# A change to a kernel

A Trainium2 kernel in raw Bass. Each change is traced through the code before it is run; then its result is given, and at the end why.

## The inputs

From the reference program:

~~~python
D_MODEL = 1024
BATCH = 1
SEQ = 256
DEPTH = 1
HEAD_DIM = 64
N_HEADS_MOBA = 8
N_HEADS_SB = 8
W_MOBA = N_HEADS_MOBA * HEAD_DIM
W_SB = N_HEADS_SB * HEAD_DIM
MOBA_BLOCK = 256
MOBA_TOPK = 3
Q_CHUNK = 128
PEER_HEADS = 8
PEER_NKEYS = 128
PEER_N_EXPERTS = PEER_NKEYS * PEER_NKEYS
PEER_QDIM = 256
PEER_HALF = PEER_QDIM // 2
PEER_TOPK = 16
PEER_TOK_CHUNK = 128
RMS_EPS = 1e-6
IN_SPLITS = [W_MOBA, W_MOBA, W_MOBA, W_SB, W_SB, W_SB, D_MODEL, D_MODEL]
IN_WIDTH = sum(IN_SPLITS)
DEPTH_2 = 2
GRID_W = 64
CTX_LEN = 256
N_MIXERS = 3
FFN_HIDDEN = -(-8 * D_MODEL // (3 * 256)) * 256
CONV_WIDTH = 3
MLA_HEADS = D_MODEL // 64
MLA_Q_LORA = 3 * D_MODEL // 4
MLA_KV_LORA = D_MODEL // 4
MLA_NOPE = 64
MLA_ROPE = 32
MLA_V = 64
DIFF_HEADS = 8
DIFF_HEAD_DIM = D_MODEL // (2 * DIFF_HEADS)
ROPE_THETA = 10000.0
NORM_EPS = 1e-6
Q_BLOCK = 128
_drawn_inputs = setup_inputs
def setup_inputs(seed=0):
    out = dict(first_inputs(seed))
    for name, value in second_inputs(seed + 1).items():
        if name != "x":
            out[name + "_2"] = value
    return out
def setup_inputs(seed=0):
    import zlib
    import numpy as np
    out = dict(_drawn_inputs(seed))
    spreads = {}
    factors = {'norm1_g': 3.566,
     'norm2_g': 2.682,
     'final_norm_g': 4.859,
     'ctx_2': 4.269,
     'norm_mix_g_2': 4.061,
     'norm_ffn_g_2': 19.633,
     'conv_b_2': 32.649,
     'mla_q_norm_g_2': 31.418,
     'mla_kv_norm_g_2': 42.054,
     'mla_qn_nope_g_2': 41.968,
     'mla_qn_rope_g_2': 64.0,
     'mla_kn_nope_g_2': 51.268,
     'mla_kn_rope_g_2': 52.587}
    for name, (base, spread) in spreads.items():
        noise = np.random.default_rng([zlib.crc32(name.encode()), seed]).standard_normal(out[name].shape)
        drawn = base * np.exp(spread * noise) if base else spread * noise
        out[name] = jnp.asarray(drawn.astype(out[name].dtype))
    for name, factor in factors.items():
        out[name] = (out[name] * factor).astype(out[name].dtype)
    return out
~~~

## The kernel

This version passes the check below. Parts that the changes do not touch are left out, as marked.

~~~python
from contextlib import ExitStack
import numpy as np
import concourse.bass as bass
from concourse import mybir
P = 128
T = 256
D = 1024
KD = D // P
HID = 2816
KH = HID // P
HEADS = 8
DH = 64
# ... lines 13 to 19 left out
BANKS = 4
# ... lines 21 to 49 left out
EARLY = [("qkv", 0)]
for _s in range(1, FIRST):
    EARLY += [("qkv", _s)] + mod_turns(_s - 1)
for _s in range(HALVES + 3):
    EARLY += mod_turns(beat_mods(_s)[0])
    if _s in BEAT:
        EARLY.append(chunk_name(BEAT[_s]))
    EARLY += mod_turns(beat_mods(_s)[1])
    if _s >= 4 and _s % 2 == 0:
        EARLY.append(("pair", (_s - 4) // 2))
    if 2 <= _s < HALVES + 2:
        EARLY.append(("turn", _s - 2))
# ... lines 62 to 98 left out
PEER += [("peer_scores", _g) for _g in range(3, 8)]
MIXES = [("turn_ctx", _g) for _g in range(4)] + [("mix", 0), ("mixnorm_ctx", 0), ("mix", 1), ("mix", 2), ("mix", 3)]
CONV_OUTS = [("conv_out_lat", 0), ("mixnorm1_ctx", 0)] + [("conv_out_lat", _s) for _s in range(1, 4)]
# ... lines 102 to 108 stand in the diff
          + layer0("ctx", [("conv_in_ctx", 12, 12)])
          + layer0("lat", [("mixnorm_lat", 0, 1), ("conv_in_lat", 12, 12)])
          + [("mixnorm1_lat", 0, 1), ("mla_in", 5, 6),
             ("heads", 11, 0), ("kvq", 0, len(KVQ)),
             ("mla_attention", 0, len(MATT)), ("mla_out", 4, 4), ("ffnnorm1", 0, 1), ("up_1", 22, 22),
             ("down_1", 11, 4), ("turn_out", 0, 4)])
CHUNK = firsts([(n, c) for n, c, _ in STAGES])
GROUP = firsts([(n, g) for n, _, g in STAGES])
PLACE = {x: GROUP["early"] + n for n, x in enumerate(EARLY)} | {x: GROUP["outs"] + n for n, x in enumerate(OUTS)} | {x: GROUP["peer"] + n for n, x in enumerate(PEER)}
# ... lines 118 to 122 left out
RUNS = [("qkv", 20), ("mix", 4), ("peer_q", 8), ("conv_in_lat", 12), ("up_lat", 33), ("up_1", 33)]
NORM_RUNS = ["qkv", "peer_q", "conv_in_lat", "up_lat", "up_1"]
RUN_OF = {"qkv": ("qkv", 0), "gates": ("qkv", 12), "mix": ("mix", 0), "peer_q": ("peer_q", 0), "conv_in_lat": ("conv_in_lat", 0), "up_lat": ("up_lat", 0), "down_lat": ("up_lat", 22),
          "up_1": ("up_1", 0), "down_1": ("up_1", 22)}
# ... lines 127 to 132 left out
SLOTS_P = 256
GROUPS_P = SLOTS_P // TOPK
# ... lines 135 to 142 left out
CTX_AT = ([("conv_in", _s, 4 * _s) for _s in range(12)] + [("convolve", _g, 44 + 2 * _g) for _g in range(4)]
          + [("conv_out", _s, 62 + 4 * _s) for _s in range(4)]
          + [("norm", 0, 90)] + [("up", _s, 98 + 4 * _s) for _s in range(8)]
# ... lines 146 to 152 stand in the diff
        return 4 * (s // 4), D
    if kind == "conv_out":
        return 0, D
    cols = UP_COLS[s // 8]
    return 8 * (s // 8) + s // 4 % 2 * (cols // WIDE), cols
# ... lines 158 to 164 stand in the diff
SEEN = [slice(0, P), slice(P, P + T)]
PACK = P + T
VROWS = firsts([("norm1", 8), ("norm2", 8), ("final", 8), ("mix", 16), ("ffn", 16), ("conv_k", 24),
                ("conv_b", 8), ("q_lat", 6), ("kv_lat", 2), ("c", 8), ("c_ctx", 8), ("qn", 1), ("qr", 1), ("kn", 1), ("kr", 1),
                ("end", 0)])
CCOLS = firsts([("ident", 128), ("ones", 256), ("mean", 128), ("mean_rope", 128), ("turn", 128), ("cos", T), ("sin", T),
                ("iota", 16), ("row", 4), ("eps", 1), ("eps2", 1), ("end", 0),
                ("dist", P + T), ("strict", P + T), ("all", 0)])
def constants():
    c = np.zeros((P, CCOLS["all"]), np.float32)
    def put(name, a):
        c[:a.shape[0], CCOLS[name]:CCOLS[name] + a.shape[1]] = a
    put("ident", np.eye(P))
    put("ones", np.ones((P, 256)))
    put("mean", np.kron(np.eye(2), np.full((NOPE, NOPE), 1.0 / NOPE)))
    put("mean_rope", np.kron(np.eye(4), np.full((ROPE, ROPE), 1.0 / ROPE)))
    axis, half = ROPE // 2, ROPE // 4
# ... lines 182 to 194 left out
    for tile in range(2):
# ... lines 196 to 198 left out
        c[:, CCOLS["dist"] + put_at:CCOLS["dist"] + put_at + s.size] = np.where(s <= q, q - s, BIG)
        c[:, CCOLS["strict"] + put_at:CCOLS["strict"] + put_at + s.size] = np.where(s < q, 0.0, -BIG)
    c[:, CCOLS["iota"]:CCOLS["iota"] + 16] = np.arange(16)
    r = np.arange(P)[:, None]
    put("row", np.concatenate([(r % 64 == 32 * half + np.arange(2)[None, :]) for half in range(2)], axis=1).astype(np.float32))
    c[:, CCOLS["eps"]] = EPS
    c[:, CCOLS["eps2"]] = EPS * EPS
    return c
def program(nc, w, consts_dram, out_dram):
    with ExitStack() as ctx:
        def sb(name, shape, dt=F32):
            return ctx.enter_context(nc.sbuf_tensor(name, shape, dt))
        def sem(name):
            return ctx.enter_context(nc.semaphore(name))
        bank = [ctx.enter_context(nc.psum_tensor(f"bank{b}", [P, 512], F32)) for b in range(BANKS)]
# ... lines 214 to 219 left out
        consts = sb("consts", [P, CCOLS["end"]])
# ... lines 221 to 225 left out
        h_lat = sb("h_lat", [P, KD, T])
# ... lines 227 to 268 left out
        x_tok = view(more, 9472, 2, D)
        ctx_tok = view(big, 0, 2, D)
        masks = view(more, 13824, 2 * PACK)
        vrows = view(more, 13568, P)
# ... lines 273 to 293 left out
        vbuf = [view(more, D * j, D) for j in (6, 7, 0, 1, 8, 9, 10, 11)]
# ... lines 295 to 301 left out
        w_hi = [over(f"high_weights{b}", [P, SLOT], more_at + 4 * SLOT * ((b - CHUNK["conv_in_lat"]) % SLOTS))
# ... lines 303 to 328 left out
        out_tok = view(big, 0, 2, D)
        ident = consts[:, CCOLS["ident"]:CCOLS["ident"] + P]
        ones = consts[:, CCOLS["ones"]:CCOLS["ones"] + 256]
        mean = consts[:, CCOLS["mean"]:CCOLS["mean"] + P]
        mean_rope = consts[:, CCOLS["mean_rope"]:CCOLS["mean_rope"] + P]
        turn = consts[:, CCOLS["turn"]:CCOLS["turn"] + P]
        cos = consts[:, CCOLS["cos"]:CCOLS["cos"] + T]
        sin = consts[:, CCOLS["sin"]:CCOLS["sin"] + T]
        dist = masks[:, 0:PACK]
        strict = masks[:, PACK:2 * PACK]
        iota = consts[:, CCOLS["iota"]:CCOLS["iota"] + 16]
        eps = consts[:, CCOLS["eps"]:CCOLS["eps"] + 1]
        eps2 = consts[:, CCOLS["eps2"]:CCOLS["eps2"] + 1]
        sum_halves = consts[:, CCOLS["row"]:CCOLS["row"] + 4]
# ... lines 343 to 349 stand in the diff
        s_keys = sem("keys_landed")
        w_landed = [sem(f"weights_landed{s}") for s in range(SLOTS)]
        w_free = [sem(f"weights_free{s}") for s in range(SLOTS)]
        full = [sem(f"bank_full{b}") for b in range(BANKS)]
# ... lines 354 to 420 left out
        s_out = sem("out_stored")
# ... lines 422 to 433 left out
        def bank_of(stage, s):
            return group(stage, s) % BANKS
# ... lines 436 to 441 left out
        def wait_full(eng, stage, s, i=0):
            g = group(stage, s)
            eng.wait_ge(full[g % BANKS], i + (g // BANKS + 1))
        def wait_free(eng, stage, s, i=0):
            g = group(stage, s)
            eng.wait_ge(free[g % BANKS], i + (g // BANKS + 1))
# ... lines 448 to 453 left out
        def wait_emptied(eng, stage, s, i=0):
            g = group(stage, s)
            eng.wait_ge(free[g % BANKS], i + (g // BANKS + 2))
# ... lines 457 to 465 left out
        def wait_all_emptied(eng, stage, n):
            for s in range(max(0, n - BANKS), n):
                wait_emptied(eng, stage, s)
# ... lines 469 to 478 left out
        def _(sp):
            def load(stage, s, i, src, shape):
                wait_slot(sp, stage, s, i)
                b = slot_of(stage, s)
                n = shape[0] * shape[1]
                sp.dma_start(ring[b][:, 0:n].rearrange("p (k n) -> p k n", k=shape[0]), src)\
                    .then_inc(w_landed[b], 16)
            def load_wide(stage, m, n, kt=KD, cols=WIDE, first=0):
                mv = m.rearrange("(k p) n -> p k n", p=P)
                for j, s, i in steps(sp, 0, n):
                    load(stage, s, i, mv[:, :, bass.ds(j * cols + first, cols)], (kt, cols))
            def load_deep(stage, m, n):
                mv = m.rearrange("(k p) n -> p k n", p=P)
                load(stage, 0, 0, mv[:, 0:2, :], (2, D))
                for j, s, i in steps(sp, 1, n - 2):
                    load(stage, s, i, mv[:, bass.ds(j * 2, 2), :], (2, D))
                load(stage, n - 1, 0, mv[:, 2 * n - 2:2 * n, :], (2, D))
# ... lines 496 to 499 left out
            def load_context():
                for j in range(3):
                    load_columns("conv_in_ctx", 4 * j, w["conv_w_in_2"][0], D * j, D)
                load_columns("conv_out_ctx", 0, w["conv_w_out_2"][0], 0, D)
                for j in range(3):
                    load_columns("up_ctx", 8 * j, w["ffn_w_gate_2"][0], D * j, UP_COLS[j])
                    load_columns("up_ctx", 8 * j + 4, w["ffn_w_up_2"][0], D * j, UP_COLS[j])
                load_deep("down_ctx", w["ffn_w_down_2"][0], 11)
            def load_ffn(up, down, layer):
                gv = w["ffn_w_gate_2"][layer].rearrange("(k p) n -> p k n", p=P)
                uv = w["ffn_w_up_2"][layer].rearrange("(k p) n -> p k n", p=P)
                for j, s, i in steps(sp, 0, 11, 2):
# ... lines 512 to 514 left out
            def load_layer0(s, first):
# ... lines 516 to 518 left out
                sp.wait_ge(v_landed[(SLOTS_P - 1) % VBUFS], 16 * ((SLOTS_P - 1) // VBUFS + 1))
                for j, c, i in steps(sp, 2, 10):
                    load(first, c, i, mv[:, :, bass.ds(j * WIDE, WIDE)], (KD, WIDE))
                load_wide(f"conv_out_{s}", w["conv_w_out_2"][0], 4)
# ... lines 523 to 530 stand in the diff
            for s in range(SLOTS, 12):
                if s == 6:
                    sp.dma_start(masks, consts_dram[:, CCOLS["end"]:CCOLS["all"]]).then_inc(s_masks, 16)
                load("qkv", s, 0, wi[:, :, s * WIDE:(s + 1) * WIDE], (KD, WIDE))
            load_wide("gates", w["w_in"][0], 8, first=12 * WIDE)
            for stage, key in (("out_moba", "w_out_moba"), ("out_sb", "w_out_sb")):
                mv = w[key][0].rearrange("(k p) n -> p k n", p=P)
                for s in range(2):
                    load(stage, s, 0, mv[:, :, s * 512:(s + 1) * 512], (4, 512))
            wait_emptied(sp, "pair", HALVES // 2 - 1)
            sp.dma_start(ctx_tok, w["ctx_2"][0].rearrange("(a p) d -> p a d", p=P)).then_inc(s_context, 16)
            load_wide("mix", w["w_mix_out"][0], 4)
            sp.dma_start(keys, w["peer_sub_keys"][0].rearrange("h b n c -> n (h b) c")).then_inc(s_keys, 16)
            load_wide("peer_q", w["peer_w_q"][0], 8)
            load_context()
            load_layer0("lat", "conv_in_lat")
# ... lines 547 to 556 left out
            for s in range(8):
                load("heads", 2 + s, 0, mv[:, :, 2 * QH * s:2 * QH * (s + 1)], (6, 2 * QH))
            s, pairs = KV_CHUNKS[2]
# ... lines 560 to 569 stand in the diff
                if j == 1:
                    pool.wait_ge(s_sq_free, 1)
                if j >= 3:
# ... lines 573 to 575 left out
                at = D * (quad % (MOD_QUADS // 2))
                nc.gpsimd.dma_start(mod_w[j % 3], mv[:, 2 * part:2 * part + 2, at:at + D]).then_inc(m_landed[j % 3], 16)
# ... lines 578 to 598 left out
            for n in range(SLOTS_P):
                fetch_v(n)
                if n + UBUFS < SLOTS_P:
# ... lines 602 to 609 left out
            for half in range(2):
                rows = slice(64 - 64 * half, 128 - 64 * half)
                nc.gpsimd.tensor_copy(kcat[rows, half::2, :], kpe[rows, :].unsqueeze(1).to_broadcast([64, MH // 2, 2 * T]))\
# ... lines 613 to 615 left out
        def _(pe):
            def product(stage, rhs, kt, i, s, cols=WIDE, width=T, group=None):
# ... lines 618 to 628 left out
                mm.then_inc(full[bank_of(stage, g)], 1)
# ... lines 630 to 635 left out
            def turns(stage, g, pieces):
                wait_free(pe, stage, g)
                b = bank[bank_of(stage, g)]
                for col, src in pieces:
                    n, m = src.shape[0], src.shape[1]
                    mm = nc.tensor.transpose(b[0:m, col:col + n], src, ident[0:n, 0:n])
                mm.then_inc(full[bank_of(stage, g)], 1)
            def norm(stage):
# ... lines 644 to 648 left out
                mm.then_inc(full[bank_of(stage, 0)], 1)
            def norm_stream(stage):
                wait_free(pe, stage, 0)
                b = bank[bank_of(stage, 0)]
                for g in range(4):
                    pe.wait_ge(s_bank_sq, 4 * STREAMS.index(stage) + g + 1)
                    for k in (2 * g, 2 * g + 1):
                        mm = nc.tensor.matmul(b[:, 0:T], ones[:, 0:P], sq[:, k, :], start=(k == 0), stop=(k == KD - 1))
                mm.then_inc(full[bank_of(stage, 0)], 1)
            def three(out, hi, lo, b, cut, start, stop, high=None, **more_args):
                high = w_hi[b] if high is None else high
# ... lines 660 to 663 left out
            def product_split(stage, i, s, n=None):
# ... lines 665 to 678 left out
                mm.then_inc(full[bank_of(stage, s)], 1)
            def first_pair(stage, n):
# ... lines 681 to 686 left out
                for k in range(KD):
                    pe.wait_ge(s_x_lo, KD * n + k + 1)
                    for c in range(2):
# ... lines 690 to 697 left out
                        if k == KD - 1:
                            mm.then_inc(full[bank_of(stage, c)], 1)
            def down_chunk_split(stage, j, s, i, first, last, banks=range(4)):
                _, _, slot, count = split_of(stage, s)
                pe.wait_ge(w_split[slot], i + count)
                for k in range(2):
                    for m in range(2 * banks[0], 2 * banks[-1] + 2):
# ... lines 705 to 712 left out
                        if last and k == 1 and m % 2 == 1:
                            mm.then_inc(full[b], 1)
# ... lines 715 to 732 left out
            def down_chunk(stage, j, s, i, first, last):
                wait_weights(pe, stage, s, i)
                wt = ring[slot_of(stage, s)].rearrange("p (k n) -> p k n", k=2)
                for k in range(2):
                    for m in range(KD):
                        b = bank_of(stage, m // 2)
                        mm = nc.tensor.matmul(
                            bank[b][:, (m % 2) * T:(m % 2) * T + T], wt[:, k, m * P:(m + 1) * P],
# ... lines 741 to 745 left out
                        if last and k == 1 and m % 2 == 1:
                            mm.then_inc(full[b], 1)
# ... lines 748 to 759 left out
            def mod_turn(quad):
# ... lines 761 to 763 left out
                for m in range(4):
                    mm = nc.tensor.matmul(bank[b][:, 0:16].rearrange("p (h m s) -> p m h s", h=2, m=4)[:, m],
                                          mrow[:, quad % 2, m * P:(m + 1) * P], sum_halves, start=True, stop=True)
                mm.then_inc(full[b], 1)
            def lat(k):
                return nlat[:, k, :]
            def con(k):
                return ncon[:, k, :]
            def turn_tokens(stage, src):
# ... lines 773 to 784 stand in the diff
                    return
                _, _, slot, count = split_of("qkv", s)
                pe.wait_ge(w_split[slot], count)
                wait_free(pe, "qkv", s)
                high, low = (a[slot].rearrange("p (k n) -> p k n", k=KD) for a in (w_hi, w_lo))
                for t in range(2):
                    out = bank[bank_of("qkv", s)][:, t * WIDE:(t + 1) * WIDE]
                    here = slice(t * P, (t + 1) * P)
                    for k in range(KD):
                        mm = nc.tensor.matmul(out, x_hi[:, k, here], high[:, k, :], start=(k == 0), stop=False)
                        if t == k == 0:
                            opens("qkv", s, mm)
                        nc.tensor.matmul(out, x_lo[:, k, here], high[:, k, :], start=False, stop=False)
                        mm = nc.tensor.matmul(out, x_hi[:, k, here], low[:, k, :], start=False, stop=(k == KD - 1))
                mm.then_inc(full[bank_of("qkv", s)], 1)
# ... lines 800 to 809 left out
            wait_emptied(pe, "qkv", 3)
            for s in range(HALVES + 3):
                if s < HALVES:
                    b, kind, h = s % 3, s // HEADS, s % HEADS
                    if s == HEADS:
                        wait_emptied(pe, "qkv", 9)
# ... lines 816 to 824 left out
                if s in BEAT:
                    stage, c = chunk_name(BEAT[s])
                    if stage == "qkv":
# ... lines 828 to 832 left out
                if s >= 4 and s % 2 == 0:
                    g = (s - 4) // 2
                    kind = 2 * g // HEADS
                    if 2 * g % HEADS == 0:
                        wait_emptied(pe, "qkv", 5 + 6 * kind)
# ... lines 838 to 845 left out
                    mm.then_inc(full[bank_of("pair", g)], 1)
# ... lines 847 to 855 left out
            for n, stage in enumerate(("out_moba", "out_sb")):
                for s in range(2):
                    wt = ring[slot_of(stage, s)].rearrange("p (k n) -> p k n", k=4)
                    wait_weights(pe, stage, s)
                    for g in range(2 * s, 2 * s + 2):
# ... lines 861 to 869 left out
                        mm.then_inc(full[bank_of(stage, g)], 1)
# ... lines 871 to 890 left out
            def peer_scores(g):
# ... lines 892 to 899 left out
                mm.then_inc(full[bank_of("peer_scores", g)], 1)
# ... lines 901 to 908 left out
            def deep_chunk(kind, s, rhs):
# ... lines 910 to 913 left out
                for k in range(2):
                    for m in range(cols // P):
# ... lines 916 to 924 left out
                        if s % 4 == 3 and k == 1 and m % 2 == 1:
                            mm.then_inc(full[b], 1)
# ... lines 927 to 988 left out
            mm.then_inc(full[bank_of("mixnorm_lat", 0)], 1)
# ... lines 990 to 1005 left out
            def latent_kv(m, half):
# ... lines 1007 to 1016 left out
                if half == 1:
                    mm.then_inc(full[bank_of("mla_in", m)], 1)
            def latent_kpe(half):
# ... lines 1020 to 1028 left out
                if half == 1:
                    mm.then_inc(full[bank_of("mla_in", 2)], 1)
# ... lines 1031 to 1058 left out
            def kv_pair(n):
# ... lines 1060 to 1072 left out
                mm.then_inc(full[bank_of("kv", 2 * n)], 1)
# ... lines 1074 to 1081 left out
                mm.then_inc(full[bank_of("kv", 2 * n + 1)], 1)
# ... lines 1083 to 1101 left out
            for i in range(QUADS):
# ... lines 1103 to 1114 left out
                mm.then_inc(full[bank_of("q", 2 * i + 1)], 1)
# ... lines 1116 to 1125 left out
                mm.then_inc(full[bank_of("q", 2 * i)], 1)
# ... lines 1127 to 1137 left out
            for s in range(MH + MLAG + 1):
# ... lines 1139 to 1150 left out
                if s >= MLAG + 2 and s % 2 == 0:
                    pair = (s - MLAG - 2) // 2
                    g = MATT.index(("pair", pair))
                    b = bank[bank_of("mla_attention", g)]
# ... lines 1155 to 1162 left out
                    mm.then_inc(full[bank_of("mla_attention", g)], 1)
                if 0 <= s - MLAG < MH:
                    n = s - MLAG
                    pe.wait_ge(s_prob_v, HEADS + n + 1)
                    for half in range(2):
                        turns("mla_attention", MATT.index(("turn", 2 * n + half)),
                              [(256 * a + 128 * t, mprob[n % 3][:, t, (2 * half + a) * P:(2 * half + a + 1) * P])
                               for a in range(2) for t in range(2)])
            wait_all_emptied(pe, "mla_attention", len(MATT))
# ... lines 1172 to 1180 stand in the diff
                act.sem_inc(free[b], 1)
            def start(dst, src):
                nc.scalar.dma_start(dst, src).then_inc(s_vectors, 16)
            for name, key, rows in (("norm1", "norm1_g", 8), ("norm2", "norm2_g", 8), ("mix", "norm_mix_g_2", 16),
# ... lines 1185 to 1188 left out
                start(vrows[a:a + rows, :], w[key].rearrange("l (k p) -> (l k) p", p=P))
            for name, key in (("final", "final_norm_g"), ("c_ctx", "c_ctx_2")):
                start(vrows[VROWS[name]:VROWS[name] + 8, :], w[key].rearrange("(k p) -> k p", p=P))
            start(vrows[VROWS["conv_k"]:VROWS["conv_k"] + 24, :],
                  w["conv_k_2"][0].rearrange("j (k p) -> (j k) p", p=P))
            start(brows[0:96, :], w["mod_b_2"].rearrange("l (k p) -> (l k) p", p=P))
# ... lines 1195 to 1202 stand in the diff
                src = bank[b][rows, cols]
                if len(dst.shape) == 3:
                    src = src.rearrange("p (a n) -> p a n", a=dst.shape[1])
                more_args = {} if bias is None else {"bias": bias}
                nc.scalar.activation(dst, src, func, scale=scale, **more_args).then_inc(free[b], 1)
            def leaves(stage, n, dst, per=2, **kw):
                for j, s, i in steps(act, 0, n):
                    where = bass.ds(j * per, per) if not isinstance(j, int) else slice(j * per, j * per + per)
                    leave(stage, s, dst[:, where, :], i, **kw)
            def squares(stage, g, ready):
                ready(act, g)
                here = slice(2 * g, 2 * g + 2)
                nc.scalar.activation(sq[:, here, :], h_lat[:, here, :], ACT.Square).then_inc(s_bank_sq, 1)
            def prepare_root():
                nc.scalar.activation(small_root[:, :], eps, ACT.Sqrt)
            def root(stage, d, width=T, rows=slice(0, P), slot=0):
                leave(stage, 0, std[rows, slot, 0:width], cols=slice(0, width), rows=rows,
                      func=ACT.Sqrt, scale=1.0 / d, bias=eps[rows, :])
            def high(stage, s, i=0):
                run, n, b, _ = split_of(stage, s)
                wait_weights(act, run, n, i)
                nc.scalar.activation(high_of(stage, s)[:, :], ring[b][:, :], ACT.Copy).then_inc(w_high[b], 1)
# ... lines 1225 to 1232 left out
            def gated(up, dn, n):
                for j, s, i in steps(act, 0, 11, 2):
                    high(up, 2 * s + 3, i)
                    high(up, 2 * s + 4, i)
                    act.wait_ge(s_hid, j + (11 * n + 1))
                    leave(up, 2 * s, hid_raw[:, s % 2], i, func=ACT.Silu)
# ... lines 1239 to 1248 stand in the diff
            wait_emptied(act, "vectors", 0)
            act.wait_ge(s_cvec, 1)
            for s, name in enumerate(("c", "c_ctx")):
# ... lines 1252 to 1261 left out
            def leave_modulation(quad):
                layer, m = quad // (MOD_QUADS // 2), 8 * (quad % (MOD_QUADS // 2))
                leave("mod_turn", quad, mod[:, layer, m:m + 8, :], cols=slice(0, 16))
            def leave_chunk(c):
                stage, s = chunk_name(c)
                kind, n = s // 6, s % 6
                if stage == "gates":
                    leave("gates", s, gate[:, 2 * s:2 * s + 2, :])
                elif n < 4:
                    leave("qkv", s, qk[:, 8 * kind + 2 * n:8 * kind + 2 * n + 2, :], scale=DH ** -0.5 if n < 2 else 1.0)
                else:
                    at = 512 * kind + 256 * (n - 4)
                    leave("qkv", s, vtok[:, :, at:at + 256])
            for s in range(FIRST):
                high("qkv", s + 3)
# ... lines 1277 to 1279 left out
            for s in range(HALVES + 3):
# ... lines 1281 to 1302 left out
                if s >= 4 and s % 2 == 0:
                    leave("pair", (s - 4) // 2, o_t[:, (s - 4) // 2, :], cols=slice(0, T))
                if 2 <= s < HALVES + 2:
                    leave("turn", s - 2, prob_t[(s - 2) % 2], cols=slice(0, PACK))
                if s in BEAT and BEAT[s] + 3 < 20:
                    high("qkv", BEAT[s] + 3)
# ... lines 1309 to 1312 left out
            for n in range(4):
                for j in LAST_MODS[n]:
                    mod_rows(j)
                if n < 3:
                    high("mix", n)
# ... lines 1318 to 1323 left out
            high("mix", 3)
            root("mixnorm_ctx", D)
            for g in range(4):
                squares("norm2", g, lambda eng, g: wait_emptied(eng, "mix", g))
                if g < 3:
                    high("peer_q", g)
            root("norm2", D)
            for g in range(4):
                leave("turn_keys", g, keys_t[:, 4 * g:4 * g + 4, :])
            high_input(1, None)
            def leave_x2():
                for g in range(2):
                    leave("turn_x2", g, x2_tok[:, 1, 512 * g:512 * g + 512])
            def scores(g):
                leave("peer_scores", g, score[:, g // 4, 4 * (g % 4):4 * (g % 4) + 4, :])
            for s in range(8):
                if s + 3 < 8:
                    high("peer_q", s + 3)
                leave("peer_q", s, pq[:, 2 * s:2 * s + 2, :])
                if s == 1:
# ... lines 1344 to 1351 stand in the diff
                    .then_inc(s_pexp, 1)
            def ctx_part(kind, s):
                if kind == "conv_in" and s % 4 == 3:
                    for g in range(s - 3, s + 1):
                        leave("conv_in_ctx", g, cproj[:, 2 * g:2 * g + 2, :])
                if kind == "norm":
                    root("ffnnorm_ctx", D)
                if kind == "up" and s % 8 == 3:
                    first, cols = deep_out("up", s)
# ... lines 1361 to 1366 stand in the diff
                lo = 4 * (quad % 4)
                nc.scalar.activation(gelus[:, lo:lo + 4], dots[:, lo:lo + 4], ACT.Gelu).then_inc(s_gelu, 1)
                if quad == P // 4 - 1:
                    nc.scalar.activation(wide[0][:, :], x2_tok[:, 1, :], ACT.Copy).then_inc(s_xtile, 1)
                act.wait_ge(s_wts, quad + 1)
                for n in range(4 * quad, 4 * quad + 4):
# ... lines 1373 to 1376 left out
                    nc.scalar.activation(diags[n % DIAGS], ident, ACT.Copy, scale=wts[:, n % 16:n % 16 + 1])\
# ... lines 1378 to 1380 left out
                if quad == SQUARE_FIRST // 4:
                    act.wait_ge(s_gfin, 1)
                    nc.scalar.activation(sq[:, :, 0:P], h_lat[:, :, 0:P], ACT.Square).then_inc(s_tile_sq, 1)
                if quad == SLOTS_P // 4 - 1:
# ... lines 1385 to 1390 left out
                for n in range(4 * quad - 4, 4 * quad if quad < SLOTS_P // 4 - 1 else SLOTS_P):
                    for kind, s in ctx_at(n):
                        ctx_part(kind, s)
                for s, n in enumerate(HIGH_AT):
                    if n == 4 * quad + 3:
                        act.wait_ge(s_group, GROUPS_P)
                        high("conv_in_lat", s)
            for c in range(2):
                act.wait_ge(s_padd, 1 + c)
                nc.scalar.activation(sq[:, 4 * c:4 * c + 4, P:2 * P], h_lat[:, 4 * c:4 * c + 4, P:2 * P], ACT.Square)\
# ... lines 1401 to 1403 left out
            nc.scalar.activation(std[:, 0, 0:T], bank[b][:, 0:T], ACT.Sqrt, scale=1.0 / D, bias=eps2)\
                .then_inc(s_final_root, 1)
            nc.scalar.activation(std[:, 1, 0:T], bank[b][:, T:2 * T], ACT.Sqrt, scale=1.0 / D, bias=eps)\
                .then_inc(free[b], 1)
            high_input(2, lambda k: mod[:, 0, k, 0:1])
            high("conv_in_lat", 2)
            for j, s, i in steps(act, 0, 8):
                high("conv_in_lat", s + 3, i)
                leave("conv_in_lat", s, some(cproj, j * 2, 2), i)
            high("conv_in_lat", 11)
            for s in range(8, 12):
                leave("conv_in_lat", s, cproj[:, 2 * s:2 * s + 2, :])
# ... lines 1416 to 1448 left out
            for s in range(3):
                square("mla_in", 3 + s, qlat_sq[:, 2 * s:2 * s + 2, :], QLAT ** -0.5, s_lat_sq)
                leave("mla_in", 3 + s, qlat[:, 2 * s:2 * s + 2, :])
# ... lines 1452 to 1454 left out
            def kv_pair(n):
# ... lines 1456 to 1460 left out
                leave("kv", 2 * n + 1, dst)
# ... lines 1462 to 1473 left out
            for s in range(MH + MLAG + 1):
# ... lines 1475 to 1481 left out
                if s >= MLAG + 2 and s % 2 == 0:
                    pair = (s - MLAG - 2) // 2
                    leave("mla_attention", MATT.index(("pair", pair)), o_mla[:, pair, :], cols=slice(0, T))
                if 0 <= s - MLAG < MH:
                    n = s - MLAG
                    for half in range(2):
                        leave("mla_attention", MATT.index(("turn", 2 * n + half)),
                              mprob_t[:, n % 2, 2 * half:2 * half + 2, :])
            prepare_root()
            for g in range(4):
                squares("ffnnorm1", g, lambda eng, g: wait_emptied(eng, "mla_out", g))
                if g < 3:
                    high("up_1", g)
            root("ffnnorm1", D)
# ... lines 1496 to 1502 stand in the diff
                v.sem_inc(sc_free[b], 1)
            for b in range(2):
                v.sem_inc(side_free[b], 1)
# ... lines 1506 to 1514 left out
            def spread_last(a, n):
                return a.unsqueeze(len(a.shape)).to_broadcast([*a.shape, n])
# ... lines 1517 to 1529 left out
            def low(stage, s, i=0):
                _, _, b, count = split_of(stage, s)
                v.wait_ge(w_high[b], i + count)
                tt(w_lo[b][:, :], ring[b][:, :], high_of(stage, s)[:, :].bitcast(F32), ALU.subtract)\
                    .then_inc(w_split[b], 1)
            def norm_split(n, stage, gain, shift=None, src=None):
# ... lines 1536 to 1541 left out
                for k in range(KD + 1):
                    if k < KD:
                        nc.vector.scalar_tensor_tensor(lat(k), h_lat[:, k, :], gain(k), rstd[:, 0, 0:T],
# ... lines 1545 to 1562 left out
            def hidden_split(up, dn, n):
                for j, s, i in steps(v, 0, 11, 2):
# ... lines 1565 to 1570 left out
                    tt(raw, raw, bank[b][:, :].rearrange("p (a t) -> p a t", a=2), ALU.mult).then_inc(free[b], 1)
# ... lines 1572 to 1597 left out
            def hidden_pair(k, gate_bank, up_bank):
# ... lines 1599 to 1602 left out
                tt(here, here, bank[b][:, :].rearrange("p (a t) -> p a t", a=2), ALU.mult).then_inc(free[b], 1)
# ... lines 1604 to 1625 left out
            for g in range(4):
                wait_emptied(v, "turn_x", g)
                here = slice(2 * g, 2 * g + 2)
                tt(sq[:, here, :], h_lat[:, here, :], h_lat[:, here, :], ALU.mult).then_inc(s_bank_sq, 1)
            low("qkv", 0)
            wait_emptied(v, "vectors", 0)
# ... lines 1632 to 1644 left out
            def front(n):
                b = c = n % 3
                v.wait_ge(sc_full[b], n // 3 + 1)
                scores = sbank[b][:, 0:PACK]
# ... lines 1649 to 1656 left out
                else:
                    if n - 3 >= HEADS:
                        v.wait_ge(s_prob_s, n - 3 - HEADS + 1)
                    tt(logit[:, c], scores, strict, ALU.add).then_inc(sc_free[b], 1)
# ... lines 1661 to 1691 left out
            for n, stage in enumerate(("out_moba", "out_sb")):
                v.wait_ge(s_gated, n + 1)
                for g in range(4):
# ... lines 1695 to 1697 left out
                    tt(here, here, bank[b][:, :].rearrange("p (a t) -> p a t", a=2), ALU.mult).then_inc(free[b], 1)
# ... lines 1699 to 1716 left out
            for g in range(4):
# ... lines 1718 to 1720 left out
                tt(here, here, bank[b][:, :].rearrange("p (a t) -> p a t", a=2), ALU.add).then_inc(free[b], 1)
# ... lines 1722 to 1729 left out
            def choose(g, at):
# ... lines 1731 to 1760 left out
                if at == 3:
# ... lines 1762 to 1765 left out
                    tt(shifted[:, g], best, best[:, 0:1].to_broadcast([P, TOPK]), ALU.subtract).then_inc(s_shift, 1)
# ... lines 1767 to 1794 left out
            def add_first_tile():
                for g in range(2):
# ... lines 1797 to 1799 left out
                    tt(here, here, bank[b][:, :].rearrange("p (k n) -> p k n", k=4), ALU.add).then_inc(free[b], 1)
# ... lines 1801 to 1830 left out
            for at in range(4):
                choose(0, at)
                if at < 3:
                    low("peer_q", 5 + at)
# ... lines 1835 to 1838 left out
            for n in range(SLOTS_P):
# ... lines 1840 to 1864 left out
                for s, at in enumerate(LOW_AT):
                    if n == at:
                        low("conv_in_lat", s)
            weigh(SLOTS_P // 4 - 1)
            for n in range(SLOTS_P - LATER, SLOTS_P):
                if by_vector(n) and n >= SLOTS_P - ADD_LATER:
# ... lines 1871 to 1876 stand in the diff
            norm_split(2, "mixnorm_lat", lambda k: gfin[:, 0, k:k + 1], lambda k: mod[:, 0, k, 0:1], std[:, 0, 0:T])
            wait_emptied(v, "mixnorm_lat", 0)
            settle(nc.vector.reciprocal(rstd[:, 1, 0:T], std[:, 1, 0:T]))
            for k in range(KD):
                last = nc.vector.scalar_tensor_tensor(h_lat[:, k, :], h_lat[:, k, :], vcol("final", k), rstd[:, 1, 0:T],
# ... lines 1882 to 1884 left out
            for j, s, i in steps(v, 0, 8):
                low("conv_in_lat", s + 3, i)
            low("conv_in_lat", 11)
            for s in range(8, 12):
                convolve_pair("lat", s)
            for g in range(4):
                residual_bank("conv_out_lat", 0, 0, h_lat, 0, g)
                if g == 0:
                    norm_ctx("mixnorm1_ctx", 1, 0)
                elif g < 3:
                    low("up_lat", g - 1)
# ... lines 1896 to 1898 left out
            residual("down_lat", 0, 1, h_lat, 0)
            wait_emptied(v, "mixnorm1_lat", 0)
            settle(nc.vector.reciprocal(rstd[:, 0, 0:T], std[:, 0, 0:T]))
            for k in range(KD):
                nc.vector.scalar_tensor_tensor(lat(k), h_lat[:, k, :], gmod[:, 1, 0, k, 0:1], rstd[:, 0, 0:T],
# ... lines 1904 to 1913 left out
            root = inverse_root("kv_ones")
            for k in range(2):
                b = bank_of("mla_in", k)
                scaled(kvlat[:, k, :], bank[b][:, :], vcol("kv_lat", k), root).then_inc(free[b], 1)
                wait_emptied(v, "mla_in", k)
                v.sem_inc(s_kvlat, 1)
            root = inverse_root("kpe_mean")
            b = bank_of("mla_in", 2)
            scaled(kpe, bank[b][:, :], vcol("kr", 0), root).then_inc(free[b], 1)
# ... lines 1923 to 1931 left out
            root = inverse_root("q_ones", T)
# ... lines 1933 to 1935 left out
            def kv_pair(n):
                root = inverse_root(("key_mean", n))
# ... lines 1938 to 1945 left out
            for i in range(QUADS):
                root = inverse_root(("nope_mean", i))
# ... lines 1948 to 1952 left out
                root = inverse_root(("rope_mean", i), T)
                b = bank_of("q", 2 * i + 1)
                here = roped[:, i % 2, :]
                scaled(here, bank[b][:, 0:T], vcol("qr", 0), root).then_inc(free[b], 1)
# ... lines 1957 to 1994 left out
def kernel(**inputs):
# ... lines 1996 to 2004 left out
    consts = nc.dram_tensor("in_consts_dram", arrays["in_consts_dram"].shape, F32, kind="ExternalInput").ap()
# ... lines 2006 to 2009 left out
~~~

## The check

Each version is built for the chip and then run in the instruction-level simulator with its race detector on. The run must end, and the outputs must be finite and agree with the reference within bounds. A version can fail by a data race, a semaphore race, a deadlock, NaN or inf, wrong values, a read of memory that it has not written, or a refusal by the build. The simulator fills memory that was never written with NaN and refuses most reads of bytes that still belong to an earlier tile.

## Change 1, to the kernel above

~~~diff
--- before.py
+++ after.py
@@ -102,7 +102,7 @@
 NORMS = ["norm1", "mixnorm_ctx", "norm2", "ffnnorm_ctx", "mixnorm_lat", "mixnorm1_ctx", "ffnnorm_lat", "ffnnorm1"]
 SUMS = ["mixnorm_ctx", "ffnnorm_ctx", "mixnorm1_ctx"]
 STREAMS = ["norm1", "norm2", "ffnnorm_lat", "mixnorm1_lat", "ffnnorm1"]
-STAGES = ([("turn_x", 0, 4), ("vectors", 0, 2), ("norm1", 0, 1), ("early", 0, len(EARLY)), ("qkv", 12, 0),
+STAGES = ([("turn_x", 0, 4), ("norm1", 0, 1), ("vectors", 0, 2), ("early", 0, len(EARLY)), ("qkv", 12, 0),
            ("gates", 8, 0), ("outs", 0, len(OUTS)), ("out_moba", 2, 0), ("out_sb", 2, 0), ("mixes", 0, len(MIXES)), ("mix", 4, 0),
            ("norm2", 0, 1), ("turn_keys", 0, 4),
            ("peer", 0, len(PEER)), ("peer_q", 8, 0)]
@@ -146,7 +146,7 @@
           + [("up", _s, 133 + 4 * (_s - 8)) for _s in range(8, 24)]
           + [("down", _s, 200 + 4 * _s) for _s in range(11)])
 HIGH_AT = [243, 247]
-LOW_AT = [248, 252]
+LOW_AT = [248]
 UP_COLS = [D, D, HID - 2 * D]
 def deep_out(kind, s):
     if kind == "conv_in":
@@ -158,7 +158,7 @@
 LATER = 10
 TURN_AT = 131
 SQUARE_FIRST = 160
-FIRST_SUMS = SLOTS_P - 3
+FIRST_SUMS = SLOTS_P - 9
 def ctx_at(n):
     return [(kind, s) for kind, s, at in CTX_AT if at == n]
 SCORED = [6, 5, 5, 0]
@@ -343,7 +343,8 @@
         shifted = gates_p[:, :].rearrange("p (g k) -> p g k", g=GROUPS_P)
         def vcol(name, k):
             return vec[:, VROWS[name] + k:VROWS[name] + k + 1]
-        s_tokens = sem("constants_and_tokens_landed")
+        s_tokens = sem("identity_and_tokens_landed")
+        s_consts = sem("constants_landed")
         s_vectors = sem("vectors_landed")
         s_context = sem("context_landed")
         s_masks = sem("masks_landed")
@@ -523,8 +524,10 @@
                 load_ffn(f"up_{s}", f"down_{s}", 0)
             for b in range(SLOTS):
                 sp.sem_inc(w_free[b], 1)
-            sp.dma_start(x_tok, w["x"][0].rearrange("(a p) d -> p a d", p=P)).then_inc(s_tokens, 16)
-            sp.dma_start(consts[:, :], consts_dram[:, 0:CCOLS["end"]]).then_inc(s_tokens, 16)
+            sp.dma_start(ident, consts_dram[:, 0:P]).then_inc(s_tokens, 16)
+            for t in range(2):
+                sp.dma_start(x_tok[:, t, :], w["x"][0][t * P:t * P + P, :]).then_inc(s_tokens, 16)
+            sp.dma_start(consts[:, P:CCOLS["end"]], consts_dram[:, P:CCOLS["end"]]).then_inc(s_consts, 16)
             wi = w["w_in"][0].rearrange("(k p) n -> p k n", p=P)
             for s in range(SLOTS):
                 load("qkv", s, 0, wi[:, :, s * WIDE:(s + 1) * WIDE], (KD, WIDE))
@@ -560,10 +563,13 @@
             load("heads", s, 0, kvv[:, :, 256 * pairs[0]:256 * pairs[-1] + 256], (2, 256 * len(pairs)))
             load_wide("mla_out", w["mla_w_out_2"][0], 4)
             load_ffn("up_1", "down_1", 1)
-            wait_all_emptied(sp, "turn_out", 4)
-            sp.dma_start(out_dram[0].rearrange("(a p) d -> p a d", p=P), out_tok).then_inc(s_out, 16)
-            sp.wait_ge(s_out, 16)
-        N_VECTORS = 16 * 24
+            for g in range(4):
+                half, t = g // 2, g % 2
+                wait_emptied(sp, "turn_out", g)
+                sp.dma_start(out_dram[0][t * P:t * P + P, 512 * half:512 * half + 512],
+                             out_tok[:, t, 512 * half:512 * half + 512]).then_inc(s_out, 16)
+            sp.wait_ge(s_out, 64)
+        N_VECTORS = 16 * 16
         @block.gpsimd
         def _(pool):
             for j in range(2 * MODS):
@@ -773,12 +779,22 @@
                 for g in range(4):
                     turns(stage, g, [(256 * a + 128 * t, src[:, t, (2 * g + a) * P:(2 * g + a + 1) * P])
                                      for a in range(2) for t in range(2)])
-            pe.wait_ge(s_tokens, 32)
-            turn_tokens("turn_x", x_tok)
+            for t in range(2):
+                pe.wait_ge(s_tokens, 16 * (t + 2))
+                for g in range(4):
+                    if t == 0:
+                        wait_free(pe, "turn_x", g)
+                    b = bank_of("turn_x", g)
+                    for a in range(2):
+                        mm = nc.tensor.transpose(bank[b][:, 256 * a + 128 * t:256 * a + 128 * t + 128],
+                                                 x_tok[:, t, (2 * g + a) * P:(2 * g + a + 1) * P], ident)
+                    if t == 1:
+                        mm.then_inc(full[b], 1)
+            pe.wait_ge(s_consts, 16)
+            norm_stream("norm1")
             pe.wait_ge(s_vectors, N_VECTORS)
             turns("vectors", 0, [(0, vrows[0:VROWS["end"], :])])
             turns("vectors", 1, [(0, brows[0:96, :])])
-            norm_stream("norm1")
             def qkv_chunk(s):
                 if s % 6 < 4:
                     product_split("qkv", 0, s, 0 if s == 0 else None)
@@ -1172,9 +1188,11 @@
             products("mla_out", lambda k: o_mla[:, k, :], 4)
             norm_stream("ffnnorm1")
             ffn_split("up_1", "down_1", 1)
-            wait_all_emptied(pe, "down_1", 4)
             for g in range(4):
-                turns("turn_out", g, [(P * a, h_lat[:, 4 * (g % 2) + a, (g // 2) * P:(g // 2) * P + P]) for a in range(4)])
+                half, t = g // 2, g % 2
+                for b in range(2 * half, 2 * half + 2):
+                    wait_emptied(pe, "down_1", b)
+                turns("turn_out", g, [(P * a, h_lat[:, 4 * half + a, t * P:t * P + P]) for a in range(4)])
         @block.scalar
         def _(act):
             for b in range(BANKS):
@@ -1195,8 +1213,7 @@
             for name, key, copies in (("qn", "mla_qn_nope_g_2", 2), ("qr", "mla_qn_rope_g_2", 4),
                                       ("kn", "mla_kn_nope_g_2", 2), ("kr", "mla_kn_rope_g_2", 4)):
                 r, n = VROWS[name], P // copies
-                for c in range(copies):
-                    start(vrows[r:r + 1, n * c:n * c + n], w[key])
+                start(vrows[r:r + 1, :].rearrange("p (c n) -> p c n", c=copies), w[key].unsqueeze(1).to_broadcast([1, copies, n]))
             def leave(stage, g, dst, i=0, cols=slice(0, 512), rows=slice(0, P), func=ACT.Copy, scale=1.0, bias=None):
                 wait_full(act, stage, g, i)
                 b = bank_of(stage, g)
@@ -1239,10 +1256,11 @@
                 for j, s, i in steps(act, 3, 8):
                     high(dn, s, i)
             leaves("turn_x", 4, h_lat)
+            high("qkv", 0)
+            act.wait_ge(s_consts, 16)
+            root("norm1", D)
             leave("vectors", 0, vec[:, :], cols=slice(0, VROWS["end"]))
             leave("vectors", 1, modb[:, :], cols=slice(0, 96))
-            high("qkv", 0)
-            root("norm1", D)
             high_input(0, None)
             for s in range(1, 3):
                 high("qkv", s)
@@ -1344,8 +1362,6 @@
                     leave_x2()
                 if s >= 3 and s % 2 == 1:
                     scores(s // 2 - 1)
-            for g in range(3, 8):
-                scores(g)
             def peer_exp(g):
                 act.wait_ge(s_shift, g + 1)
                 nc.scalar.activation(shifted[:, g], shifted[:, g], ACT.Exp, accum_out=sums[:, 0, g:g + 1])\
@@ -1361,6 +1377,8 @@
                     for g in range(cols // WIDE):
                         leave("up_ctx", first + g, hid[:, s - 3 + 2 * g:s - 1 + 2 * g, :], func=ACT.Silu)
             peer_exp(0)
+            for g in range(3, 8):
+                scores(g)
             peer_exp(1)
             for quad in range(SLOTS_P // 4):
                 act.wait_ge(s_dot, 4 * quad + 4)
@@ -1496,7 +1514,7 @@
             high_input(4, lambda k: mod[:, 1, 24 + k, 0:1])
             gated("up_1", "down_1", 1)
             for g in range(4):
-                leave("turn_out", g, out_tok[:, g // 2, 512 * (g % 2):512 * (g % 2) + 512])
+                leave("turn_out", g, out_tok[:, g % 2, 512 * (g // 2):512 * (g // 2) + 512])
         @block.vector
         def _(v):
             for b in range(4):
@@ -1871,6 +1889,7 @@
                     add_row(n)
                 for kind, s in ctx_at(n):
                     ctx_part(kind, s)
+            low("conv_in_lat", 1)
             add_last_tile()
             v.wait_ge(s_padd, 2)
             v.wait_ge(s_final_root, 1)
~~~

### Trace

1. The diff in order, without judgement.
- `STAGES`: `norm1` moves before `vectors`, which renumbers groups and banks.
- `LOW_AT` loses 252, and `FIRST_SUMS` goes from 253 to 247.
- New semaphore `s_consts`; `s_tokens` now counts `ident` and two halves of `x_tok`.
- SP prologue: four DMAs replace two.
- SP epilogue: four quarter stores, `s_out` to 64.
- `N_VECTORS`: 16*24 becomes 16*16.
- PE: `turn_x` is split by token tile, `norm_stream("norm1")` precedes `vectors`, and `turn_out` takes (half, t) order with waits per half.
- ACT: broadcast vector loads, a new order of `high`, `root` and `leave`, `scores(3..7)` after `peer_exp(0)`, and `turn_out` destinations.
- DVE: `low("conv_in_lat", 1)` moves behind the slot loop.

2. Bank renumbering. `turn_x` holds groups 0 to 3, so `norm1` is group 4 (bank 0) and `vectors` are groups 5 and 6 (banks 1 and 2). `early` starts at 7 as before. PE issues turn_x, norm1, vectors. ACT empties turn_x, `root("norm1", D)`, vectors 0, vectors 1. For norm1, `wait_full` needs full[0] >= 2 and the release brings free[0] to 3; for vectors 0, bank 1 needs full[1] >= 2. Both engines agree with the table, and each bank has its own pair of semaphores, so this numbering is consistent.

3. Can the new prologue order form a cycle? `norm_stream` waits for `s_bank_sq` 1 to 4. DVE gives these after `wait_emptied(v, "turn_x", g)`, before `low("qkv", 0)`. ACT runs `leaves("turn_x", 4, h_lat)`, then `high("qkv", 0)`, which needs only the weights, then `s_consts`, then `root`. DVE's `low("qkv", 0)` needs that `high`, and its `wait_emptied(v, "vectors", 0)` needs ACT's later leave, which needs PE's transposes after the norm. No arrow goes back among the printed lines.

4. Constants. `ident` is columns 0 to 127, because `CCOLS` starts with ident of width 128. The second DMA writes columns 128 to the end, and the two do not overlap. PE reads `ones` after `pe.wait_ge(s_consts, 16)`; ACT reads `eps` in `root` after its own wait of 16. One DMA increments `s_consts`, so 16 means that it has landed. The first printed DVE uses of constants lie behind later work of these engines. Any earlier use would be in lines left out.

5. The token semaphore. The increments are:
`sp.dma_start(ident, consts_dram[:, 0:P]).then_inc(s_tokens, 16)`
and, for t = 0 and 1,
`sp.dma_start(x_tok[:, t, :], ...).then_inc(s_tokens, 16)`.
SP has no wait between the three, so all can be in flight, with a total of 48. The PE loop waits `pe.wait_ge(s_tokens, 16 * (t + 2))`: t=0 needs 32, t=1 needs 48. At t=0 PE reads `ident` and `x_tok[:, 0, ...]`. Does 32 mean that exactly these two have landed?

6. Each of these three DMAs brings 16 increments, one per participating DMA engine. The Trainium skill's DMA page says that completion is not FIFO per issuing engine and that, with two DMAs in flight on one semaphore, a wait for an intermediate multiple can pass on the later DMA's early increments. Here 16 from `ident`, 8 from tile 0 and 8 from tile 1 make 32 with half of tile 0 still missing. By the count alone, `ident` plus all of tile 1 makes 32. All three have 128 partitions, so k = 16 and no order across engines is given.

7. Does something else order tile 0 before the first transpose? The preceding PE line printed is the definition of `turn_tokens`; the loop's only other wait is `wait_free(pe, "turn_x", g)`, which ACT and DVE initial increments meet and which says nothing of DMA. Nothing printed closes it. The old code waited for 32 out of 32, the whole sum, where the mixture did not matter. The t=1 wait of 48 is again the whole sum and is sound. So the wait for 32 can be met by different sets of increments, and behind it the read of `x_tok[:, 0]` is not ordered with its DMA.

8. The PSUM side of that loop. At t=0 eight transposes write columns 0 to 127 and 256 to 383 of banks 0 to 3; at t=1 they write columns 128 to 255 and 384 to 511, and `full[b]` rises on the last transpose of each bank. Nothing reads a bank before t=1 is complete there, since MATMULs complete in program order. The fp32 transposes accumulate nothing, so a bank reopened between tiles keeps tile 0's data. This part holds.

9. Vector loads. Removed copies number 2+4+2+4 = 12, replaced by 4 DMAs: 24 - 8 = 16, so `N_VECTORS` is 256. The destination is `[1, copies, n]`, and the source repeats with step 0 on the copy dimension, which the DMA page permits for a source. The wait is on the full total.

10. Output tail. For g=0, half=0, t=0, banks 0 and 1 of `down_1` hold k = 0 to 3, matching `h_lat[:, 4 * half + a, ...]`. For g=3, banks 2 and 3 are waited and k = 4 to 7 read at t=1. ACT writes `out_tok[:, g % 2, 512 * (g // 2): ...]`, and SP stores the same quarter after `wait_emptied(sp, "turn_out", g)`. `s_out` is waited at 64 = 4*16, the total. PE reaches the first `turn_out` only after all its down matmuls, so an early ACT write to `big` does not precede those reads; whether DVE's residual still reads `big` there is in lines left out.

11. Peer part. ACT now waits for `s_shift` 1 in `peer_exp(0)` before emptying scores 3 to 7. The loop has already emptied scores 0 to 2 (s = 3, 5, 7) and issued every `high("peer_q", ...)`, so DVE's `choose(0, at)` and `low("peer_q", 5 + at)` can proceed if `choose(0)` uses only the first score groups. That body is left out. `low("conv_in_lat", 1)` follows `high` at slot 247, which does not depend on it, and precedes the lat stage's use. `FIRST_SUMS` = 247 comes after the square at quad 40; its users are left out.

12. Weighing. Arithmetic, banks, output tail and vector counts hold as printed. The fault met first, at the opening of the kernel, is the wait for 32 of 48 on one semaphore shared by three unordered DMAs. With the race detector on, a wait that different increments can meet is expected to be reported, as a semaphore race rather than as wrong data, since a run in order would give right values. The remaining doubt is whether the detector treats DMAs of one queue as completing in order. The hidden `choose` body is a smaller risk of deadlock.

Verdict before the run: it fails with a semaphore race (chance of passing: 22 in 100).

### Result

The version failed with a semaphore race.

~~~text
SemaphoreRace: PE (I-2824) waits for semaphore $100 identity_and_tokens_landed >= 32, which can be met by SP (I-70) (incremented it to 16), SP (I-71) (incremented it to 32) and also by SP (I-71) (incremented it to 32), SP (I-72) (incremented it to 48): on hardware the wait may pass after either.
~~~

## Trying a fix

Steps 5 to 7 found this fault: `s_tokens` is $100, PE's wait is the one for 32, and SP's I-70, I-71 and I-72 are the loads of `ident`, tile 0 and tile 1. The repair tried here keeps tile 1's increments out of that count.

~~~diff
--- before.py
+++ after.py
@@ -345,4 +345,5 @@
             return vec[:, VROWS[name] + k:VROWS[name] + k + 1]
         s_tokens = sem("identity_and_tokens_landed")
+        s_second = sem("second_token_tile_landed")
         s_consts = sem("constants_landed")
         s_vectors = sem("vectors_landed")
@@ -527,5 +528,5 @@
             sp.dma_start(ident, consts_dram[:, 0:P]).then_inc(s_tokens, 16)
             for t in range(2):
-                sp.dma_start(x_tok[:, t, :], w["x"][0][t * P:t * P + P, :]).then_inc(s_tokens, 16)
+                sp.dma_start(x_tok[:, t, :], w["x"][0][t * P:t * P + P, :]).then_inc(s_second if t else s_tokens, 16)
             sp.dma_start(consts[:, P:CCOLS["end"]], consts_dram[:, P:CCOLS["end"]]).then_inc(s_consts, 16)
             wi = w["w_in"][0].rearrange("(k p) n -> p k n", p=P)
@@ -781,5 +782,5 @@
                                      for a in range(2) for t in range(2)])
             for t in range(2):
-                pe.wait_ge(s_tokens, 16 * (t + 2))
+                pe.wait_ge(s_second if t else s_tokens, 16 if t else 32)
                 for g in range(4):
                     if t == 0:
~~~

Only `ident` and tile 0 now feed `s_tokens`, so 32 is its whole total; tile 1 alone feeds `s_second`, whose total is 16. Neither wait can be met by a mixture, and tile 0 can still be transposed before tile 1 lands. One more semaphore is needed, and a left-out use of `s_tokens` could expect 48; both seem unlikely. The larger risk is a second fault in the moved scores or the output tail, whose partners are partly left out. Chance of passing: 77 in 100.

The patched version passed the check.

The patched version passed the check; it was not run on a chip. The run confirms that the two counters clear the reported race and that no left-out line hangs on 48 from `s_tokens`. The words "both seem unlikely" above do not fit the semaphore: the diff does add one, only whether one was free was in doubt, and the build accepted it. The patch cures the fault: both waits ask for a full total, and tile 0 can still be transposed while tile 1 is in flight, so no part of the change is given up.

## Why change 1 failed

For a wait for at least a count of DMA increments, an increment left out of that count is safe only when ordered after the wait or after the increments that it counts; tile 1's was ordered after neither. The rule agrees with the Trainium skill's DMA page, so a chip could be harmed too, not only the checker; this kernel was not run on one. Before the change, `pe.wait_ge(s_tokens, 32)` was the full total of two DMAs.

The trace in hindsight. Steps 5 to 7 decided it. Step 6's first mixture is right by the skill page's account, and the message adds a set that leaves out `ident` itself. One detail of step 7 is false: it says that ACT and DVE initial increments meet `wait_free`, but in the printed lines only ACT's `act.sem_inc(free[b], 1)` gives `free` its initial count, while DVE's go to `sc_free` and `side_free`; the conclusion, that this wait says nothing of DMA, stands. The doubt in step 12, whether the detector takes DMAs of one queue as completing in order, is settled: it does not. Step 11 left `choose` and the users of `FIRST_SUMS` open, and step 10 the DVE residual, because those lines are left out; the patched version keeps those parts of the change and passes, which settles them for the simulator only.

To carry over. When several DMAs raise one semaphore, check every wait below the full total: each increment that the wait does not count must be ordered after the wait, or after the increments that it counts. Otherwise the count does not say which DMA has landed.
